# A change to a kernel

A Trainium2 kernel in raw Bass. Each change is traced through the code before it is run; then its result is given, and at the end why.

## The inputs

From the reference program:

~~~python
D_MODEL = 1024
BATCH = 1
SEQ = 512
DEPTH = 2
N_EVEN = (DEPTH + 1) // 2
N_ODD = DEPTH // 2
NORM_EPS = 1e-6
SSD_HEAD_DIM = 64
SSD_HEADS = 16
SSD_GROUPS = 2
SSD_HEADS_PER_GROUP = SSD_HEADS // SSD_GROUPS
SSD_STATE = 128
SSD_CHUNK = 128
CONV_WIDTH = 4
D_SSM = SSD_HEADS * SSD_HEAD_DIM
CONV_DIM = D_SSM + 2 * SSD_GROUPS * SSD_STATE
GLA_HEADS = 4
GLA_KEY_DIM = D_MODEL // 2
GLA_VAL_DIM = D_MODEL
GLA_HEAD_K = GLA_KEY_DIM // GLA_HEADS
GLA_HEAD_V = GLA_VAL_DIM // GLA_HEADS
GLA_GATE_RANK = 16
GLA_GATE_NORM = 16.0
GLA_CHUNK = 64
IN_SIZES = (D_SSM, CONV_DIM, SSD_HEADS, GLA_KEY_DIM, GLA_KEY_DIM, GLA_VAL_DIM, GLA_VAL_DIM, GLA_GATE_RANK)
IN_COLS = sum(IN_SIZES)
MIX_WIDTH = D_SSM + GLA_VAL_DIM
MLA_HEADS = 16
MLA_NOPE = 64
MLA_ROPE = 32
MLA_V = 64
MLA_Q_RANK = 384
MLA_KV_RANK = 256
ROPE_THETA = 10000.0
ATTN_BLOCK = 128
FFN_HIDDEN = -(-(8 * D_MODEL) // (3 * 256)) * 256
DEPTH_2 = 1
HG_HEADS = 8
HG_DK = 128
HG_DV = 128
HG_CHUNK = 64
RET_HEADS = 4
def setup_inputs(seed=0):
    out = dict(first_inputs(seed))
    for name, value in second_inputs(seed + 1).items():
        if name != "x":
            out[name + "_2"] = value
    return out
def setup_inputs(seed=0):
    import zlib
    import numpy as np
    out = dict(_drawn_inputs(seed))
    spreads = {}
    factors = {'ssd_norm': 2.933,
     'gla_norm': 3.985,
     'mix_norm_odd': 5.926,
     'q_lora_norm': 8.0,
     'kv_lora_norm': 6.973,
     'q_nope_norm': 8.0,
     'q_rope_norm': 8.0,
     'k_nope_norm': 8.0,
     'k_rope_norm': 8.0,
     'norm_mix_w_2': 3.226,
     'hg_norm_w_2': 24.043,
     'norm_ffn_w_2': 27.424,
     'final_norm_w_2': 7.752}
    for name, (base, spread) in spreads.items():
        noise = np.random.default_rng([zlib.crc32(name.encode()), seed]).standard_normal(out[name].shape)
        drawn = base * np.exp(spread * noise) if base else spread * noise
        out[name] = jnp.asarray(drawn.astype(out[name].dtype))
    for name, factor in factors.items():
        out[name] = (out[name] * factor).astype(out[name].dtype)
    return out
~~~

## The kernel

This version passes the check below. Parts that the changes do not touch are left out, as marked.

~~~python
import math
from contextlib import ExitStack, nullcontext
import numpy as np
import concourse.bass as bass
from concourse import mybir
F32 = mybir.dt.float32
F32R = mybir.dt.float32r
I32 = mybir.dt.int32
U32 = mybir.dt.uint32
ALU = mybir.AluOpType
ACT = mybir.ActivationFunctionType
AX = mybir.AxisListType
# ... lines 13 to 26 left out
        self.sem = ctx.enter_context(nc.semaphore(name))
        self.base = 0
    def at(self, n):
        return self.base + n
# ... lines 31 to 54 left out
    for name, top, low in (("q_sum_even", 1.5, 3.0), ("q_sum_odd", 3.0, 1.5)):
# ... lines 56 to 132 left out
        self.lo_done = tally("lo_done")
# ... lines 134 to 180 left out
        at, n = CONST_AT[name]
# ... lines 182 to 184 left out
    at = CONST_AT["ident"][0]
# ... lines 186 to 266 left out
    def low(self, dve, k):
        c = self.c
        dve.wait_ge(c.input_high.sem, c.input_high.at(k + 1))
        dve.scalar_tensor_tensor(c.h_lo[:, k, :], c.xT[:, k, :], self.weight(k), c.h_hi[:, k, :].bitcast(F32),
                                 ALU.mult, ALU.subtract).then_inc(c.input_low.sem, 1)
# ... lines 272 to 319 left out
    at = slice(SLOT, SLOT + width)
# ... lines 321 to 324 left out
    at = slice(SLOT, SLOT + width)
    pool.wait_ge(c.hi_done.sem, c.hi_done.at(2))
    pool.tensor_tensor(c.w_lo[:, at], c.ring[:, at], c.w_hi[:, at].bitcast(F32), ALU.subtract).then_inc(c.lo_done.sem, 1)
class Normal:
# ... lines 329 to 334 left out
        self.made, self.high, self.low, self.odd_low = c.normal_made, c.normal_high, c.normal_low, c.normal_odd_low
# ... lines 336 to 368 left out
        def low(k):
            dve.wait_ge(self.high.sem, self.high.at(k + 1))
            dve.tensor_tensor(self.lo(k), self.whole[:, k % 4, :], self.hi(k).bitcast(F32), ALU.subtract
                              ).then_inc(self.low.sem, 1)
# ... lines 373 to 385 left out
    def ready(self, pe, k):
        if k in self.BY_POOL:
            pe.wait_ge(self.odd_low.sem, self.odd_low.at(self.BY_POOL.index(k) + 1))
        else:
            pe.wait_ge(self.low.sem, self.low.at((0, 1, 2, 4, 6).index(k) + 1))
# ... lines 391 to 418 left out
        at = slice(s * SLOT, s * SLOT + piece.shape[1])
# ... lines 420 to 427 left out
        at = slice(k * P, (k + 1) * P)
# ... lines 429 to 851 left out
    def low(self, pool, m):
        c = self.c
        pool.wait_ge(c.hi_done.sem, c.hi_done.at(1 + m))
        pool.tensor_tensor(self.slot(c.w_lo, m), self.slot(c.ring, m), self.slot(c.w_hi, m).bitcast(F32), ALU.subtract
                           ).then_inc(c.lo_done.sem, 1)
# ... lines 857 to 906 left out
class FirstTiles:
# ... lines 908 to 924 left out
    def low(self, engine, k):
        engine.wait_ge(self.cut.sem, self.cut.at(k + 1))
        engine.tensor_tensor(self.lo(k), self.src(k), self.hi(k).bitcast(F32), ALU.subtract
                             ).then_inc((self.pool_lows if k in self.by_pool else self.lows).sem, 1)
    def products(self, pe, k, tiles=(0, 1)):
        c = self.c
        if k in self.by_pool:
            pe.wait_ge(self.pool_lows.sem, self.pool_lows.at(self.by_pool.index(k) + 1))
        else:
            pe.wait_ge(self.lows.sem, self.lows.at(self.by_vector.index(k) + 1))
        at = slice(k * P, (k + 1) * P)
# ... lines 936 to 1361 left out
def forget_attention(c, q, k, F, v, out, roots, gate, masks, masks_loaded, fill, first, block):
# ... lines 1363 to 1365 left out
    with ExitStack() as ctx:
# ... lines 1367 to 1401 left out
        with nullcontext(block):
# ... lines 1403 to 1563 left out
                        fill.silu_evicted(act, 3 + a)
                head_log(H - 4, 2)
                head_root(H - 4, 2)
                first.high(act, 0)
                keep_turn(H - 2)
                keep_turn(H - 1)
                outputs(H - 2)
                first.high(act, 1)
                outputs(H - 1)
                first.high(act, 2)
                first.high(act, 3)
                first.high(act, 4)
                sum_log(H - 2)
                sum_log(H - 1)
                head_root(H - 2, 2)
                for h in range(5, H):
                    first.high(act, h)
            @block.vector
            def _(dve):
                dve.sem_inc(c.bank_free.sem, 2)
                def decay(h, l):
                    if l == 0:
                        dve.wait_ge(diag_done.sem, diag_done.at(h + 1))
                        dve.tensor_tensor(q(h), q(h), F(h), ALU.mult).then_inc(q_made.sem, 1)
                        return
                    w = 2 ** (l - 1)
                    if l == 1:
                        dve.wait_ge(q_made.sem, q_made.at(h + 1))
                    else:
                        dve.wait_ge(moved.sem, moved.at(move(h, l - 1)))
                        dve.wait_ge(grown.sem, grown.at(growth(h, l - 1)))
                    if l <= MASKED:
                        dve.wait_ge(level_done.sem, level_done.at(level(h, l - 1)))
                    else:
                        dve.wait_ge(region_done.sem, region_done.at(region(h, l - 1)))
                    n = T // (2 * w)
                    by = products(h, w).rearrange("p (n x) -> p n x", x=2)
                    halves = lambda t: t.rearrange("p (n x w) -> p n x w", x=2, w=w)
                    for t, x in ((k(h), 0), (q(h), 1)):
                        dve.tensor_tensor(halves(t)[:, :, x, :], halves(t)[:, :, x, :],
                                          by[:, :, 1 - x].unsqueeze(2).broadcast_to([P, n, w]), ALU.mult).then_inc(moved.sem, 1)
                    dve.tensor_tensor(products(h, 2 * w), by[:, :, 0], by[:, :, 1], ALU.mult).then_inc(grown.sem, 1)
                def keep(h, l):
                    n = level(h, l) - 1
                    dve.wait_ge(level_done.sem, level_done.at(n + 1))
                    if n < 4:
                        dve.wait_ge(zeroed.sem, zeroed.at(1))
                        dve.wait_ge(masks_loaded.sem, masks_loaded.at(16))
                    if l == 0 and h >= 4:
                        dve.wait_ge(summed.sem, summed.at(h - 3))
                    masked(h, l, n % 2).then_inc(kept.sem, 1)
                def keep_base(h):
                    dve.wait_ge(region_done.sem, region_done.at(region(h, LV - 1)))
                    masked(h, MASKED, BASE[h % 2]).then_inc(base_kept.sem, 1)
                def masked(h, l, bank):
                    return dve.copy_predicated(A[:, h % 4, :].rearrange("p (n t) -> p n t", t=P),
                                               cut(masks, l).unsqueeze(1).broadcast_to([P, NCH, P]),
                                               c.ps[:, bank, :].rearrange("p (n t) -> p n t", t=P))
                def states(h):
                    if h >= 2:
                        dve.wait_ge(summed.sem, summed.at(h - 1))
                    dve.wait_ge(s_summed.sem, s_summed.at(h + 1))
                    for j in range(CARRY):
                        n = CARRY * h + j
                        bank = cut(c.ps[:, STATE[h], :], j)
                        if j:
                            dve.wait_ge(s_made.sem, s_made.at(n))
                            dve.scalar_tensor_tensor(S[:, h % 2, j, :], S[:, h % 2, j - 1, :], dec[:, h, j:j + 1], bank,
                                                     ALU.mult, ALU.add).then_inc(s_made.sem, 1)
                        else:
                            dve.tensor_copy(S[:, h % 2, 0, :], bank).then_inc(s_made.sem, 1)
                def last_gate(h):
                    dve.wait_ge(fill.curved.sem, fill.curved.at(h + 1))
                    dve.wait_ge(o_squared.sem, o_squared.at(h + 1))
                    dve.tensor_tensor(out(h), c.ps[:, OUT[h], :], gate(h), ALU.mult).then_inc(last_gated.sem, 1)
                def normal(h):
                    if h < H - 2:
                        dve.wait_ge(gated.sem, gated.at(h + 1))
                    else:
                        dve.wait_ge(last_gated.sem, last_gated.at(h - H + 3))
# ... lines 1644 to 1649 stand in the diff
                    for l in range(1, LV + 1):
                        for h in (a, a + 1):
                            if l <= MASKED:
                                keep(h, l - 1)
                            decay(h, l)
                            if l == LV:
                                keep_base(h)
                            if (h, l) == (H - 2, LV - 1):
                                normal(0)
                        if a and l in (2, 3):
# ... lines 1660 to 1665 stand in the diff
                normal(1)
                normal(2)
                first.low(dve, 1)
                last_gate(H - 2)
                normal(3)
                first.low(dve, 2)
                last_gate(H - 1)
                normal(4)
                first.low(dve, 3)
                normal(5)
                first.low(dve, 4)
                first.low(dve, 5)
                normal(6)
                normal(7)
                first.low(dve, 6)
                first.low(dve, 7)
            @block.gpsimd
            def _(pool):
                def gated_head(h):
                    pool.wait_ge(o_free.sem, o_free.at(h + 1))
                    pool.wait_ge(fill.curved.sem, fill.curved.at(h + 1))
                    pool.tensor_tensor(out(h), out(h), gate(h), ALU.mult).then_inc(gated.sem, 1)
                pool.sem_inc(c.lo_done.sem, 2)
# ... lines 1689 to 1700 stand in the diff
                gated_head(5)
                pool.wait_ge(base_kept.sem, base_kept.at(H))
                fill.low_both(pool)
    c.spend(1, zeroed)
    c.spend(H, diag_done, q_made, base_kept, turned, turn_kept, summed, o_squared, o_summed, o_log, o_rstd)
    c.spend(H - 2, sum_kept, o_free, gated)
    c.spend(2, last_gated)
    c.spend(H * MASKED, level_done, kept)
    c.spend(2 * H, region_done)
    c.spend(2 * H * LV, moved)
    c.spend(H * LV, grown)
    c.spend(H, s_summed)
    c.spend(CARRY * H, s_made)
    fill.close(direct=True, both=True)
class Decayed:
    def __init__(self, c, ctx, early, q, k, B):
        self.c, self.q, self.k, self.B = c, q, k, B
        self.across = c.sb(ctx, "k_across", [P, 4, T // 2])
        self.moved = c.sb(ctx, "moved", [P, 8, T])
        self.A = c.sb(ctx, "scores", [P, 2, T])
        self.later = c.sb(ctx, "later", [P, P], I32)
        self.dec = c.sb(ctx, "chunk_decay", [P, 4, NCH])
        self.E = c.sb(early, "decays", [P, 2, 2, T])
        self.gain = c.sb(early, "gains", [P, 3, 4, 8])
        tally = c.tally
        self.spread, self.grown, self.shrunk, self.gains_left, self.gains = (
            tally("spread"), tally("grown"), tally("shrunk"), tally("gains_left"), tally("gains"))
        self.decayed, self.carried, self.zeroed = tally("decayed"), tally("carried"), tally("zeroed")
    def kend(self, h):
        return self.moved[:, 2 * h, :]
    def qbegin(self, h):
        return self.moved[:, 2 * h + 1, :]
    def middles(self):
        return self.B[:].rearrange("p h (n w) -> p h n w", w=64)[:, :, :, 31]
    def vector(self, dve):
        B4 = self.B[:].rearrange("p h (j w) -> p h j w", w=P)
        mid = self.middles()
        def spread(h):
            if h >= 2:
                dve.wait_ge(self.decayed.sem, self.decayed.at(2 * (h - 1)))
            b = self.B[:, h, :].rearrange("p (n w) -> p n w", w=64)
            dve.tensor_tensor(self.E[:, h % 2, 0, :].rearrange("p (n w) -> p n w", w=64), b,
                              b[:, :, 31:32].broadcast_to([P, 8, 64]), ALU.subtract).then_inc(self.spread.sem, 1)
        def decay(h):
            q, k = self.q(h), self.k(h)
            dve.wait_ge(self.grown.sem, self.grown.at(h + 1))
            dve.scalar_tensor_tensor(q, q, 128.0 ** -0.5, self.E[:, h % 2, 1, :], ALU.mult, ALU.mult).then_inc(self.decayed.sem, 1)
            dve.wait_ge(self.shrunk.sem, self.shrunk.at(h + 1))
            dve.tensor_tensor(k, k, self.E[:, h % 2, 0, :], ALU.mult).then_inc(self.decayed.sem, 1)
        spread(0)
        spread(1)
        dve.tensor_tensor(self.gain[:, 0, :, :].rearrange("p h (j x) -> p h j x", x=2),
                          B4[:, :, :, P - 1].unsqueeze(3).broadcast_to([P, 4, NCH, 2]),
                          mid.rearrange("p h (j x) -> p h j x", x=2), ALU.subtract).then_inc(self.gains_left.sem, 1)
        dve.tensor_tensor(self.gain[:, 1, :, 0:4], mid[:, :, 1:8:2], mid[:, :, 0:8:2], ALU.subtract).then_inc(self.gains_left.sem, 1)
        dve.memset(self.A[:], 0.0).then_inc(self.zeroed.sem, 1)
        dve.tensor_copy(self.later[:], self.c.tri).then_inc(self.zeroed.sem, 1)
        for h in range(4):
            decay(h)
            if h + 2 < 4:
                spread(h + 2)
    def carry(self, dve):
        for h in range(4):
            def by(to, of, gain):
                n = gain.shape[1]
                dve.tensor_tensor(to.rearrange("p (n w) -> p n w", w=64), of, gain.unsqueeze(2).broadcast_to([P, n, 64]),
                                  ALU.mult).then_inc(self.carried.sem, 1)
            dve.wait_ge(self.decayed.sem, self.decayed.at(2 * h + 2))
            dve.wait_ge(self.gains.sem, self.gains.at(3))
            halves = self.k(h).rearrange("p (n w) -> p n w", w=64)
            by(self.kend(h), halves, self.gain[:, 0, h, :])
            by(self.across[:, h, :], halves[:, 0:8:2, :], self.gain[:, 1, h, 0:4])
            by(self.qbegin(h), self.q(h).rearrange("p (n w) -> p n w", w=64), self.gain[:, 2, h, :])
        dve.wait_ge(self.carried.sem, self.carried.at(12))
    def steps(self):
        def exps(h):
            def step(act):
                act.wait_ge(self.spread.sem, self.spread.at(h + 1))
                if h >= 2:
                    act.wait_ge(self.decayed.sem, self.decayed.at(2 * (h - 1)))
# ... lines 1781 to 2065 left out
    fill.close(direct=True, both=True)
# ... lines 2067 to 2071 left out
        self.low = c.sb(ctx, "gk_low", [P, 4, T])
# ... lines 2073 to 2103 left out
        c, low = self.c, self.low
# ... lines 2105 to 2268 left out
                    def low(p, m):
                            u, at = m % 2, slice((2 * (m % 2) + m // 2) * D, (2 * (m % 2) + m // 2 + 1) * D)
                            pool.wait_ge(c.hi_done.sem, c.hi_done.at(1 + m) + p * 4)
                            pool.tensor_tensor(c.w_lo[:, at], c.ring[:, u * SLOT:u * SLOT + D], c.w_hi[:, at].bitcast(F32),
                                               ALU.subtract).then_inc(c.lo_done.sem, 1)
# ... lines 2274 to 2422 left out
                def low(p):
                    at = slice(p % 2 * SLOT, p % 2 * SLOT + pieces[p].shape[1])
                    pool.wait_ge(c.hi_done.sem, c.hi_done.at(p + 1))
                    pool.tensor_tensor(c.w_lo[:, at], c.ring[:, at], c.w_hi[:, at].bitcast(F32), ALU.subtract
                                       ).then_inc(c.lo_done.sem, 1)
# ... lines 2428 to 3093 left out
    def low(self, dve, t):
        dve.wait_ge(self.high_made.sem, self.high_made.at(t + 1))
        dve.tensor_tensor(self.lo(t), self.whole[:, t % 4, :], self.hi(t).bitcast(F32), ALU.subtract
                          ).then_inc(self.low_made.sem, 1)
# ... lines 3098 to 3133 left out
    def low(self, dve, k):
        dve.wait_ge(self.high_made.sem, self.high_made.at(k + 1))
        dve.tensor_tensor(self.lo(k), self.a(k), self.hi(k).bitcast(F32), ALU.subtract).then_inc(self.low_made.sem, 1)
# ... lines 3137 to 3231 left out
LOW = -3e38
# ... lines 3233 to 3245 left out
def top16(dve, values, alt, out_v, out_i):
    return [lambda n: dve.max(out_v(n)[:, 0:8], values(n)),
            lambda n: dve.max_index(out_i(n)[:, 0:8], out_v(n)[:, 0:8], values(n)),
            lambda n: dve.match_replace(alt(n), out_v(n)[:, 0:8], values(n), LOW),
# ... lines 3250 to 3274 left out
def peer_stream(c, hh, hl, out):
    nc, d = c.nc, c.dram
    w = d["w_peer_q"]
    with ExitStack() as ctx:
# ... lines 3279 to 3356 left out
        with nc.Block() as block:
# ... lines 3358 to 3574 left out
                def low(m, i):
                    pool.wait_ge(c.hi_done.sem, c.hi_done.at(1) + m)
                    pool.tensor_tensor(at_slot(c.w_lo, i), at_slot(c.ring, i), at_slot(c.w_hi, i).bitcast(F32), ALU.subtract
                                       ).then_inc(c.lo_done.sem, 1)
# ... lines 3579 to 3733 left out
            def _(dve):
# ... lines 3735 to 3748 left out
                def choose(t):
                    ch.link(dve.tensor_copy(tf[:, t].rearrange("p m k -> p (m k)"), ti[:, t].rearrange("p m k -> p (m k)")))
                    def index(s):
                        return (tf[:, t].rearrange("p (h s) m -> p h s m", s=2)[:, :, s, :].unsqueeze(2)
                                .broadcast_to([P, 8, K16, K16]))
                    def pick(s):
                        return hot[:, s, :, :].rearrange("p (h k) m -> p h k m", k=K16)
                    Lanes(ch, 2).run([
# ... lines 3757 to 3762 left out
                        lambda s: dve.tensor_tensor(pick(s), pick(s), index(s), ALU.mult),
# ... lines 3764 to 3828 left out
                def low(n, i):
                    dve.wait_ge(weight_hi_done.sem, weight_hi_done.at(1) + n)
                    dve.tensor_tensor(weight_lo[:, i, :], act_in[:, i, :], weight_hi[:, i, :].bitcast(F32), ALU.subtract
                                      ).then_inc(weight_lo_done.sem, 1)
# ... lines 3833 to 4002 left out
~~~

## The check

Each version is built for the chip and then run in the instruction-level simulator with its race detector on. The run must end, and the outputs must be finite and agree with the reference within bounds. A version can fail by a data race, a semaphore race, a deadlock, NaN or inf, wrong values, a read of memory that it has not written, or a refusal by the build. The simulator fills memory that was never written with NaN and refuses most reads of bytes that still belong to an earlier tile.

## Change 1, to the kernel above

~~~diff
--- before.py
+++ after.py
@@ -1644,6 +1644,7 @@
                     dve.wait_ge(o_rstd.sem, o_rstd.at(h + 1))
                     first.normal(dve, h)
                 EVICT = ((0, 3), (0, 5), (0, 7), (2, 4), (2, 7), (4, 4), (4, 7), (6, 4))
+                LOW = ((0, 4), (0, 6), (2, 2), (2, 6), (4, 2), (4, 6))
                 for a in range(0, H, 2):
                     decay(a, 0)
                     decay(a + 1, 0)
@@ -1660,6 +1661,8 @@
                             states(a + l - 4)
                         if (a, l) in EVICT:
                             fill.evict(dve, EVICT.index((a, l)))
+                        if (a, l) in LOW:
+                            fill.low(dve, LOW.index((a, l)) + 2)
                 states(H - 2)
                 states(H - 1)
                 first.low(dve, 0)
@@ -1689,12 +1692,8 @@
                 pool.memset(A[:], 0.0).then_inc(zeroed.sem, 1)
                 fill.low(pool, 0)
                 fill.low(pool, 1)
-                for m in range(2, 6):
-                    fill.low(pool, m)
                 gated_head(0)
                 gated_head(1)
-                fill.low(pool, 6)
-                fill.low(pool, 7)
                 gated_head(2)
                 gated_head(3)
                 gated_head(4)
~~~

### Trace

1. Hunks.
   - Hunk 1 adds the table `LOW = ((0, 4), (0, 6), (2, 2), (2, 6), (4, 2), (4, 6))` in the vector program.
   - Hunk 2 adds `fill.low(dve, LOW.index((a, l)) + 2)`. It touches `ring`, `w_hi`, `w_lo`, `hi_done` and `lo_done`.
   - Hunk 3 removes pieces 2 to 7 of `fill.low` from gpsimd. Pieces 0 and 1, the gated heads and `fill.low_both(pool)` stay there.

2. Does each piece run exactly once? The indices 0 to 5 plus 2 give pieces 2, 3, 4, 5, 6, 7. The loop is `for a in range(0, H, 2)` and `for l in range(1, LV + 1)`. `EVICT` already uses l = 7, so 2, 4 and 6 occur. The outer values 0, 2 and 4 occur, since `gated_head(5)` and the eight evictions show H = 8. The total stays eight lows, and `lo_done` receives the same final count. No increment is lost.

3. Is the operand legal on the new engine? The printed body is `pool.tensor_tensor(self.slot(c.w_lo, m), self.slot(c.ring, m), self.slot(c.w_hi, m).bitcast(F32), ALU.subtract)`. The parameter is named `pool`, but any engine handle can be passed, so `dve` is the issuer. All three operands are sliced from the same buffers that gpsimd used, which lie in SBUF because the Trainium skill gives GpSimd no PSUM access. `Normal` has the vector engine do the same kind of subtraction. No new allocation appears.

4. Could the vector queue wait on itself? The order there is evict 0 at (0,3), low 2 at (0,4), evict 1 at (0,5), low 3 at (0,6), evict 2 at (0,7). Next come low 4 at (2,2), evict 3 at (2,4), low 5 at (2,6), evict 4 at (2,7), low 6 at (4,2), evict 5 at (4,4), low 7 at (4,6), evict 6 at (4,7) and evict 7 at (6,4). Each low stands before the eviction of the same number. The places of the matching high cuts and products on the other queues are left out, so a cycle is neither shown nor excluded there.

5. The removed gpsimd block took its own `hi_done` waits with it. The gated heads have their own waits, `o_free` and `fill.curved`, so they do not lean on the removed ones. `fill.low_both(pool)` comes after `base_kept.at(H)`. The vector engine issues the final `keep_base` well after low 7 at (4,6), with waits on work in between, so the mixed increments at that end are far apart.

6. Who now increments `lo_done`? Gpsimd gives `pool.sem_inc(c.lo_done.sem, 2)`, then low 0 and low 1. The vector engine gives lows 2 to 7. Before the change one queue gave all of them in sequence, so a count of n named one set of pieces. Is low 1 ordered before low 2 now?
   - Low 1 on gpsimd waits for `hi_done.at(2)`.
   - Low 2 on the vector engine waits for `hi_done.at(3)`.
   - Reaching three high cuts implies that the second high cut was made. It does not imply that gpsimd has finished subtracting it.

7. Could slot reuse supply the missing order? Pieces 0 and 2 share a slot by the two-slot arrangement suggested by the two opening lows, so recutting that slot plausibly follows the use of piece 0. That orders low 0 before low 2. Piece 1 lies in the other slot, and nothing printed makes high 2 follow low 1. Evict 0 at (0,3) belongs to the first piece as numbered; its body is left out. `keep` waits for `zeroed`, which gpsimd raises before low 0 and so does not cover low 1.

8. A count after the opening credit of 2: low 0 makes 3. The fourth increment can be low 1 or low 2. A waiter that needs the first two pieces can pass on 0 and 2 while low 1 is still running. It could then use an unfinished `w_lo` slot or release a `ring` slot still being read. The Trainium skill describes engines as independent streams joined only by semaphores, so the two queues supply no mutual order.

9. Does the pattern recur later? Lows 3 to 7 come from one queue, and evict 1 at (0,5) plausibly follows piece 1's product, so the open pair is low 1 against low 2. Elsewhere the kernel keeps separate counters per engine: `odd_low` beside `low`, and `pool_lows` beside `lows`. Here the two engines share `lo_done`.

10. Weighing: engine legality, coverage and totals close. The earliest likely fault is the fourth `lo_done` increment, which either engine can supply. A hidden wait in the high cut or in evict 0 could order low 1 first, and a hidden cycle is a lesser possibility. The forecast is a semaphore race.

Verdict before the run: it fails with a semaphore race (chance of passing: 30 in 100).

### Result

The version failed with a semaphore race.

~~~text
SemaphoreRace: DVE (I-11164) increments semaphore 110:lo_done from 248 to 249 and is not ordered after SP (I-10089)'s wait for it >= 248, which can be met by Pool (I-11674) (incremented it to 248) and also by this update: on hardware the wait may pass after either.
~~~

## Trying a fix

Step 8 names it: taking the opening count as 244, the credit and Pool's lows 0 and 1 reach 248, and DVE's low 2 makes 249. SP's wait for 248 cannot tell them apart. DVE must hold low 2 until low 1 has counted.

~~~diff
--- before.py
+++ after.py
@@ -1663,4 +1663,5 @@
                             fill.evict(dve, EVICT.index((a, l)))
                         if (a, l) in LOW:
+                            dve.wait_ge(c.lo_done.sem, c.lo_done.at(4))
                             fill.low(dve, LOW.index((a, l)) + 2)
                 states(H - 2)
~~~

Credit 2 plus lows 0 and 1 make `at(4)`, so every vector low comes after the increments that SP's wait counted. Pool's lows need only earlier high cuts, so the wait likely adds no cycle. At the end `base_kept.at(H)` puts `low_both` after low 7. The risks are a base that treats the credit differently, since `fill.close` is left out, and a hidden fault in the vector order. Chance of passing: 77 in 100.

The patched version passed the check.

The pass bears out the missing order between the two queues, in the simulator and not on a chip. The wait cures the fault: the vector queue's first low follows Pool's low 1. It gives up the overlap of low 2 with low 1; pieces 2 to 7 stay on the vector engine. Later turns of the wait are already met and add no order. The opening count of 244 and SP's use of its wait are inferred, since the lines that set them are left out.

## Why change 1 failed

For a wait for at least a count, an increment that the wait did not count and that could also meet it has to be ordered after that wait or after the increments it counted. Before the change, one queue's program order gave this for all eight lows.

Engines are independent streams joined by semaphores, by the Trainium skill, so the early pass is possible on a chip. SP's next act is not printed; a reload of the ring slot still being read is likely, and its damage was not run.

The trace in hindsight. The forecast was right. Step 6 decided it, by finding that the two high-cut waits leave low 1 and low 2 unordered, and step 8's count from the opening credit fits the message. Step 7 rested on a guess about slots and reloads, and step 8's uses of `w_lo` and `ring` rested on waiters left out; the message names SP as the waiter. The pass of the patched version, with the same table and placement, settles step 4's doubt about a cycle, in the simulator, and agrees with step 5 that `fill.low_both(pool)` comes too late to mix with low 7.

To carry over. When part of a series of increments on one counted semaphore moves to another engine, check at each handover that the new engine's first increment is ordered after every wait that it could also meet, or after the increments that this wait counts; otherwise the count no longer names which pieces are done.
